# A change to a kernel

A Trainium2 kernel in raw Bass for eight cores. Each change is traced through the code before it is run; then its result is given, and at the end why.

## The inputs

From the reference program:

~~~python
D_MODEL = 1024
BATCH = 8
SEQ = 2048
DEPTH = 2
N_EVEN = (DEPTH + 1) // 2
N_ODD = DEPTH // 2
CONV_DIM = D_MODEL // 2
CONV_WIDTH = 3
HGRN_HEADS = 4
HGRN_EXPAND = 128
HGRN_HEAD_V = (D_MODEL // 2) // HGRN_HEADS
HGRN_KEY_DIM = HGRN_HEADS * HGRN_EXPAND
HGRN_VAL_DIM = HGRN_HEADS * HGRN_HEAD_V
HGRN_CHUNK = 64
EVEN_SPLITS = [CONV_DIM] * 3 + [HGRN_KEY_DIM] * 2 + [HGRN_VAL_DIM] * 2
EVEN_IN = sum(EVEN_SPLITS)
EVEN_MIX = CONV_DIM + HGRN_VAL_DIM
RET_HEADS = 4
RET_HEAD_K = D_MODEL // RET_HEADS
RET_HEAD_V = 2 * RET_HEAD_K
RET_K_DIM = RET_HEADS * RET_HEAD_K
RET_V_DIM = RET_HEADS * RET_HEAD_V
RET_CHUNK = 128
ROPE_BASE = 10000.0
ODD_SPLITS = [RET_K_DIM, RET_K_DIM, RET_V_DIM, RET_V_DIM]
ODD_IN = sum(ODD_SPLITS)
FFN_HIDDEN = -(-(8 * D_MODEL) // (3 * 256)) * 256
EPS = 1e-6
def setup_inputs(seed: int = 0) -> dict:
    key = jax.random.key(seed)
    ks = jax.random.split(key, 16)
    f32 = jnp.float32
    def dense(k, shape, fan_in):
        return jax.random.normal(k, shape, f32) * (fan_in ** -0.5)
    def gain(k, shape):
        return 1.0 + 0.02 * jax.random.normal(k, shape, f32)
    return {
        "x": jax.random.normal(ks[0], (BATCH, SEQ, D_MODEL), f32),
        "positions": jnp.broadcast_to(jnp.arange(SEQ, dtype=jnp.int32), (BATCH, SEQ)),
        "norm_mix_w": gain(ks[1], (DEPTH, D_MODEL)),
        "norm_ffn_w": gain(ks[2], (DEPTH, D_MODEL)),
        "norm_final_w": gain(ks[3], (D_MODEL,)),
        "even_w_in": dense(ks[4], (N_EVEN, D_MODEL, EVEN_IN), D_MODEL),
        "conv_w": dense(ks[5], (N_EVEN, CONV_WIDTH, CONV_DIM), CONV_WIDTH),
        "hgrn_lb_logits": 0.1 * jax.random.normal(ks[6], (N_EVEN + 1, HGRN_KEY_DIM), f32),
        "hgrn_norm_w": gain(ks[7], (N_EVEN, HGRN_VAL_DIM)),
        "even_w_out": dense(ks[8], (N_EVEN, EVEN_MIX, D_MODEL), EVEN_MIX),
        "odd_w_in": dense(ks[9], (N_ODD, D_MODEL, ODD_IN), D_MODEL),
        "ret_norm_w": gain(ks[10], (N_ODD, RET_V_DIM)),
        "odd_w_out": dense(ks[11], (N_ODD, RET_V_DIM, D_MODEL), RET_V_DIM),
        "ffn_w_in": dense(ks[12], (DEPTH, D_MODEL, 2 * FFN_HIDDEN), D_MODEL),
        "ffn_w_out": dense(ks[13], (DEPTH, FFN_HIDDEN, D_MODEL), FFN_HIDDEN),
    }
~~~

## The kernel

This version passes the check below. Parts that the changes do not touch are left out, as marked.

~~~python
import math
import numpy as np
import concourse.bass as bass
import concourse.mybir as mybir
from concourse.bass_utils import run_bass_kernel_spmd
F32 = mybir.dt.float32
BF16 = mybir.dt.bfloat16
I32 = mybir.dt.int32
AF = mybir.ActivationFunctionType
ALU = mybir.AluOpType
D = 1024
KD = 8
FF = 2816
SL = 2048
T = SL // 128
GS = 512
# ... lines 17 to 22 stand in the diff
CW2 = TWO_PI - CW1
ARENA = 16144
# ... lines 25 to 27 left out
HS, HB, LNC = 48, 52, 56
ROPE = 18
EV, F0, RT, F1, FIN = 0, 1, 2, 3, 4
def ffn_groups():
    return [[0, 1], [2, 3, 4], [5, 6, 7], [8, 9, 10]]
# ... lines 33 to 40 left out
    for cp in range(2):
        for i, nm in enumerate("abc"):
# ... lines 43 to 45 left out
    for hh in range(4):
# ... lines 47 to 53 left out
    def ffn(l):
        for grp in ffn_groups():
            for jp in grp:
                in_tile(("ffg", l, jp), ("ffn_w_in", l), [(jp * 256, 256)])
                in_tile(("ffu", l, jp), ("ffn_w_in", l), [(FF + jp * 256, 256)])
            for jp in grp:
                out_tile(("ffo", l, jp), ("ffn_w_out", l), jp * 256)
    ffn(0)
    for hh in range(4):
        in_tile(("rq", hh), ("odd_w_in", 0), [(hh * 256, 256)])
        in_tile(("rk", hh), ("odd_w_in", 0), [(1024 + hh * 256, 256)])
        for i in range(2):
            half_tile(("rv", hh, i), ("odd_w_in", 0), i * 4, 2048 + hh * 512)
        for i in range(2):
            half_tile(("rg", hh, i), ("odd_w_in", 0), i * 4, 4096 + hh * 512)
        out_tile(("ro", hh, 0), ("odd_w_out", 0), hh * 512)
        out_tile(("ro", hh, 1), ("odd_w_out", 0), hh * 512 + 256)
# ... lines 71 to 75 left out
    for i, (tag, kind, (name, l), where) in enumerate(sched):
# ... lines 77 to 96 left out
    def mark(self, ins, *event, by=1):
        self.n += by
        ins.then_inc(self.sem, by)
        self.values[(self.name,) + event] = self.n
        return self.n
    def at(self, *event):
        return self.values.get((self.name,) + event, 1)
class Banks:
    def __init__(self, nc, values):
        self.ps = [nc.psum_tensor("pm%d" % i, [128, 512], F32).__enter__() for i in range(8)]
        self.full = [Signal(nc, "bank_full%d" % i, values) for i in range(8)]
        self.free = [Signal(nc, "bank_free%d" % i, values) for i in range(8)]
        self.where = {}
    def take(self, pe, bank, *use):
        self.where[use] = bank
        pe.wait_ge(self.free[bank], self.full[bank].n)
        return self.ps[bank]
    def fill(self, ins, *use):
        self.full[self.where[use]].mark(ins, *use)
    def release(self, ins, *use):
        ins.then_inc(self.free[self.where[use]].sem, 1)
    def of(self, *use):
        return self.ps[self.where[use]]
    def filled(self, *use):
        b = self.where[use]
        return self.full[b], self.full[b].at(*use)
    def freed(self, *use):
        b = self.where[use]
        return self.free[b], self.full[b].at(*use)
# ... lines 126 to 129 left out
    def wait_ge(self, signal, value):
        if self.past.get(signal.name, 0) < value:
            self.e.wait_ge(signal.sem, value)
            self.past[signal.name] = value
class Norm:
# ... lines 135 to 137 left out
    def step(self):
        n = self.n
        self.n += 1
        if n < T:
            yield ("ms", self.p, n)
        if 1 <= n < T + 1:
            yield ("scale", self.p, n - 1)
        if 3 <= n < T + 3:
            yield ("flip", self.p, n - 3)
    def upto(self, t):
        while self.n < t + 4:
# ... lines 149 to 154 stand in the diff
            for jj in (j - 2, j - 1):
                if 0 <= jj < NJ:
# ... lines 157 to 198 left out
    for i in range(T + 1):
# ... lines 200 to 211 left out
            yield ("out", i)
        if i >= 1:
# ... lines 214 to 267 stand in the diff
        self.t = t
        self.off = 0
        self.top = nelem
    def reset(self, off=0):
        self.off = off
    def f(self, n):
        o = self.off
        self.off += (n + 15) // 16 * 16
        assert self.off <= self.top, (self.off, self.top)
        return self.t[:, o:o + n]
    def b(self, n):
        return self.f((n + 1) // 2).bitcast(BF16)[:, 0:n]
# ... lines 280 to 283 left out
def emit(values):
    nc = bass.Bass("TRN2", target_bir_lowering=False, dynamic_dma_scratch_size=4096)
    dr = {}
    def din(name, shape, dt=F32):
        dr[name] = nc.dram_tensor(name, shape, dt, kind="ExternalInput").ap()
# ... lines 289 to 311 left out
    ident = sbt("ident", [128, 128], BF16)
    cmask = sbt("cmask", [128, 128], F32)
    smask = sbt("smask", [128, 512], F32)
# ... lines 315 to 322 left out
    nst = sbt("nst", [128, 64], F32)
    AR = Arena(sbt("arena", [128, ARENA], F32), ARENA)
# ... lines 325 to 329 left out
    G = AR.f(4 * T).rearrange("p (h c) -> p h c", h=4)
# ... lines 331 to 346 left out
    cosT = AR.f_top(SL)
    sinT = AR.f_top(SL)
# ... lines 349 to 371 stand in the diff
    ot = [AR.f_top(D) for _ in range(NOT)]
    def sig(name):
        return Signal(nc, name, values)
# ... lines 375 to 381 stand in the diff
    u_edge, lg_ok, edge_ok, ex_ok, exp_ok = sig("u_edge"), sig("lg_ok"), sig("edge_ok"), sig("ex_ok"), sig("exp_ok")
    lb_dve, lb_act = sig("lb_dve"), sig("lb_act")
# ... lines 384 to 386 left out
    rot_in, rot_ok, gs_ok, var_ok, rstd_ok = sig("rot_in"), sig("rot_ok"), sig("gs_ok"), sig("var_ok"), sig("rstd_ok")
    stb_ok, ys_ok, rs_ok, ot_ok = sig("stb_ok"), sig("ys_ok"), sig("rs_ok"), sig("ot_ok")
    bk = Banks(nc, values)
    w_done = {}
# ... lines 391 to 393 left out
    def w_at(tag):
        return w_in[slot(tag)], 16 * (windex[tag] // NS + 1)
    def w_cols(tag):
        return ring[:, slot(tag), :].rearrange("p (k c) -> p k c", k=8)
    def w_half(tag):
        return ring[:, slot(tag), :].rearrange("p (k c) -> p k c", k=4)
    def w_rows(tag):
        return ring[:, slot(tag), :].rearrange("p (r c) -> p r c", r=2)
# ... lines 402 to 411 stand in the diff
        def bank2():
            rot["flip"] += 1
            return 6 + (rot["flip"] - 1) % 2
# ... lines 415 to 420 stand in the diff
                mm = eng.matmul(out, lhsT=lhs[i], rhs=rhs[i], start=i == 0, stop=i == n - 1)
            bk.fill(mm, *use)
        def flip(out, src, n, use):
            for k in range(n):
                tr = eng.transpose(out=out[:, k * 128:(k + 1) * 128], in_=src[:, k * 128:(k + 1) * 128], identity=ident[:])
            bk.fill(tr, *use)
        def hn_cols(g):
# ... lines 428 to 440 stand in the diff
            elif s[0] == "conv":
                _, g, cc = s
                pe.wait_ge(*bk.freed("flip", EV, g * TPG + TPG - 1))
                cs = slice((cc % 2) * 128, (cc % 2 + 1) * 128)
                for nm in "acb":
                    w = w_cols((nm, cc // 2))
                    p = bk.take(pe, bank8(), "conv", nm, g, cc)
                    pe.wait_ge(*w_at((nm, cc // 2)))
# ... lines 449 to 503 left out
            elif s[0] == "out":
# ... lines 505 to 520 left out
                if t < T - 1:
                    pk = bk.take(pe, bank8(), "kv", t)
                    pe.wait_ge(*bk.freed("k_flip", t))
                    for hh in range(4):
                        hs_ = slice(hh * 128, (hh + 1) * 128)
                        mm = eng.matmul(pk[:, hs_], lhsT=ktc[t % 2][:, hs_], rhs=V_c[t % 2][:, hs_], start=True, stop=True)
                    bk.fill(mm, "kv", t)
            elif s[0] == "rec_out":
                t = s[1]
                for half in range(2):
                    p = bk.take(pe, bank8(), "rec_out", t, half)
                    pe.wait_ge(*bk.freed("yflip", t))
                    for i in (2, 3):
                        pe.wait_ge(*w_at(("eo", i)))
                        w_done[("eo", i)] = ("rec_out", t, half)
                    project(p[:, :], [mixt[t % 2][:, j, :] for j in range(4)],
# ... lines 537 to 543 stand in the diff
                    w = w_cols((nm, l, jp))
                    p = bk.take(pe, bank6(), nm, l, gi, c, g)
                    pe.wait_ge(*w_at((nm, l, jp)))
                    project(p[:, 0:GS], [w[:, k, cs] for k in range(KD)], hn_cols(g), (nm, l, gi, c, g))
                    w_done[(nm, l, jp)] = (nm, l, gi, c, g)
            elif s[0] == "down":
                _, l, gi, t = s
                grp = ffn_groups()[gi]
                nk = 2 * len(grp)
                for half in range(2):
                    p = bk.take(pe, bank6(), "down", l, gi, t, half)
                    for j in range(nk):
                        pe.wait_ge(*bk.freed("ffu", l, gi, j, t // TPG))
                    for jp in grp:
                        pe.wait_ge(*w_at(("ffo", l, jp)))
                        w_done[("ffo", l, jp)] = ("down", l, gi, t, half)
                    project(p[:, :], [aT[:, j, t * 128:(t + 1) * 128] for j in range(nk)],
# ... lines 561 to 627 stand in the diff
        ident_in.mark(eng.dma_start(out=ident_f[:], in_=dr["c_ident"]), by=16)
        act.wait_ge(lb_dve, lb_dve.at("diff"))
        lb_act.mark(eng.activation(out=small[:, 40:44], in_=small[:, 36:40], func=AF.Sigmoid, scale=1.0), "sig")
        lb_act.mark(eng.activation(out=small[:, 44:48], in_=small[:, 36:40], func=AF.Sigmoid, scale=-1.0), "one_minus")
        act.wait_ge(lb_dve, lb_dve.at("half"))
# ... lines 633 to 639 stand in the diff
                act.wait_ge(*h_ready(p, t))
                if p > EV:
# ... lines 642 to 697 left out
            elif s[0] == "out":
                t = s[1]
                act.wait_ge(*bk.filled("o", t))
# ... lines 701 to 705 left out
            elif s[0] == "yflip":
                t = s[1]
                act.wait_ge(*bk.filled("yflip", t))
                pt = bk.of("yflip", t)[:, :].bitcast(BF16)
# ... lines 710 to 743 stand in the diff
            dve.wait_ge(*bk.filled(*use))
            hs = h[:, t, half * 512:(half + 1) * 512]
            bk.release(eng.tensor_tensor(out=hs, in0=bk.of(*use)[:, :], in1=hs, op=ALU.add), *use)
        dve.wait_ge(ident_in, 16)
        ident_ok.mark(eng.tensor_copy(out=ident[:], in_=ident_f[:]))
        dve.wait_ge(cpk_in, 16)
        lb_dve.mark(eng.tensor_tensor(out=small[:, 36:40], in0=lbl[:, 0:4], in1=lbl[:, 4:8], op=ALU.subtract), "diff")
        dve.wait_ge(lb_act, lb_act.at("one_minus"))
        lb_dve.mark(eng.tensor_scalar(out=small[:, 48:52], in0=small[:, 44:48], scalar1=0.5, scalar2=None, op0=ALU.mult), "half")
        dve.wait_ge(lb_dve, lb_dve.at("half"))
        lb_dve.mark(eng.tensor_tensor(out=small[:, 52:56], in0=small[:, 40:44], in1=small[:, 48:52], op=ALU.add), "bias")
# ... lines 755 to 758 left out
        rt_it = 0
        for s in order:
# ... lines 761 to 814 left out
            elif s[0] == "scores":
# ... lines 816 to 821 left out
                lo = eng.tensor_tensor(out=sT[0:64, :, 0:64], in0=pv[0:64, :, 0:64], in1=cmask[0:64, 0:64].unsqueeze(1).to_broadcast([64, 4, 64]),
# ... lines 823 to 842 left out
            elif s[0] == "y":
# ... lines 844 to 848 left out
                for hh in range(4):
                    hs_ = slice(hh * 128, (hh + 1) * 128)
                    yy = eng.scalar_tensor_tensor(out=y_c[t % 2][:, hs_], in0=po[:, hs_], scalar=hs[:, 8 + hh:9 + hh], in1=gate[t % 2][:, hs_],
                                                  op0=ALU.mult, op1=ALU.mult)
                bk.release(yy, "o", t)
            elif s[0] == "rec_out":
                for half in range(2):
                    dve.wait_ge(*bk.freed("conv_out", s[1], half))
                    h_add(s[1], half, "rec_out", s[1], half)
            elif s[0] == "ffn" and s[1] == 0:
# ... lines 859 to 869 stand in the diff
                _, l, gi, t = s
                for half in range(2):
                    h_add(t, half, "down", l, gi, t, half)
            elif s[0] == "rope" and s[1] < 4 * ROPE:
# ... lines 874 to 904 left out
                else:
# ... lines 906 to 981 stand in the diff
                dve.wait_ge(rs_ok, rs_ok.at(u))
# ... lines 983 to 985 left out
    def pool_program(eng):
        pool = Engine(eng)
        issued, used = 0, set()
        def load_weights(issued):
            while issued < len(wlist) and (issued < NS or issued - NS in used):
                if issued >= NS:
                    pool.wait_ge(*bk.filled(*w_done[wlist[issued - NS][0]]))
# ... lines 993 to 1002 left out
        for s in order:
# ... lines 1004 to 1039 left out
            elif s[0] == "out":
# ... lines 1041 to 1044 left out
                pool.wait_ge(pool_step, pool_step.n)
                head_rs.mark(eng.tensor_tensor(out=hs[:, 8:12], in0=hs[:, 4:8], in1=nst[:, 62:63].to_broadcast([128, 4]), op=ALU.pow), t)
                if t < T - 1:
                    n = t + 1
# ... lines 1049 to 1085 stand in the diff
            x_in[t].mark(eng.dma_start(out=h[:, t, :], in_=xv[:, t, :]), by=16)
        cmask_in.mark(eng.dma_start(out=cmask[:], in_=dr["c_mask"]), by=16)
        smask_in.mark(eng.dma_start(out=smask[:], in_=dr["c_smask"]), by=16)
        gwn_in.mark(eng.dma_start(out=gwn, in_=dr["hgrn_norm_w"].partition_broadcast(128)), by=16)
        for cb in range(4):
            if cb == 0:
                sp.wait_ge(*bk.freed("flip", F0, T - 1))
# ... lines 1093 to 1106 stand in the diff
            out_done[t % NOT].mark(eng.dma_start(out=ov[:, t, :], in_=ot[t % NOT]), by=16)
        for i in range(NOT):
            sp.wait_ge(out_done[i], out_done[i].n)
# ... lines 1110 to 1129 left out
    rv = np.zeros((128, 12))
    for hh in range(4):
# ... lines 1132 to 1168 left out
def kernel(**inputs):
    x = np.asarray(inputs["x"])
    B, SL, _ = x.shape
    if SL not in _CACHE:
# ... lines 1173 to 1177 left out
~~~

## The check

Each version is built for the chip and then run in the instruction-level simulator with its race detector on. The run must end, and the outputs must be finite and agree with the reference within bounds. A version can fail by a data race, a semaphore race, a deadlock, NaN or inf, wrong values, a read of memory that it has not written, or a refusal by the build. The simulator fills memory that was never written with NaN and refuses most reads of bytes that still belong to an earlier tile.

## Change 1, to the kernel above

~~~diff
--- before.py
+++ after.py
@@ -17,6 +17,8 @@
 NG = SL // GS
 TPG = GS // 128
 NJ = 4 * NG
+NT = 4 * T
+NR = 4 * NG
 EPS = 1e-6
 TWO_PI = 2.0 * math.pi
 CW1 = 6.28125
@@ -149,6 +151,7 @@
             yield from self.step()
 def program_steps():
     np0, npf, np1, npg = Norm(EV), Norm(F0), Norm(RT), Norm(F1)
+    count = {"gate_up": 0, "rope": 0}
     def jobs_early(i):
         j = i + 5
         if i % 2 == 1:
@@ -214,54 +217,76 @@
             yield ("rec_out", i - 1)
         yield from jobs_late(i)
     yield ("used", [("hi", 0), ("hi", 1), ("hg", 0), ("hg", 1), ("eo", 2), ("eo", 3)])
-    def ffn(l, norm, hook):
-        side = 0
-        yield ("ffn", l)
+    def gate_up(l, norm, gi, li, jp, ci, g):
+        yield from norm.upto(g * TPG + TPG - 1)
+        yield ("gate_up", l, gi, li * 2 + ci, jp, ci, g, count["gate_up"] % 2)
+        count["gate_up"] += 1
+        if norm.n < T + 3:
+            yield from norm.step()
+        elif l == 0:
+            yield ("rope", count["rope"])
+            count["rope"] += 1
+    def ffn(l, norm, hook, begun=()):
         for gi, grp in enumerate(ffn_groups()):
             for li, jp in enumerate(grp):
-                for ci in range(2):
-                    for g in range(NG):
-                        yield from norm.upto(g * TPG + TPG - 1)
-                        yield ("gate_up", l, gi, li * 2 + ci, jp, ci, g)
-                        if norm.n < T + 3:
-                            yield from norm.step()
-                        elif l == 0:
-                            yield ("rope", side)
-                            side += 1
+                if gi == 0 and li == 0:
+                    where = [(ci, g) for g in range(NG) for ci in range(2)]
+                else:
+                    where = [(ci, g) for ci in range(2) for g in range(NG)]
+                for ci, g in where:
+                    if gi > 0 or li > 0 or g not in begun:
+                        yield from gate_up(l, norm, gi, li, jp, ci, g)
                 yield ("used", [("ffg", l, jp), ("ffu", l, jp)])
             for t in range(T):
                 yield ("down", l, gi, t)
                 if gi == 3:
                     yield from hook(t)
             yield ("used", [("ffo", l, jp) for jp in grp])
-    yield from ffn(0, npf, lambda t: np1.step())
-    for hh in range(4):
-        yield ("head", hh)
-        for which in "qk":
-            for g in range(NG):
-                if hh == 0:
-                    yield from np1.upto(g * TPG + TPG - 1)
-                yield ("rotary", hh, which, g)
-                if hh == 0 and np1.n < T + 3:
-                    yield from np1.step()
-            yield ("used", [("r" + which, hh)])
-        for i in range(T + 3):
-            if hh == 3 and i >= 5:
-                yield from npg.step()
-            if 0 <= i - 3 < T:
-                yield ("ret_flip", hh, i - 3)
-            if i < T:
-                yield ("ret_in", hh, i)
-            if 0 <= i - 3 < T:
-                yield ("ret_out", hh, i - 3, 0)
-            if 0 <= i - 1 < T:
-                yield ("ret_mix", hh, i - 1)
-            if 0 <= i - 3 < T:
-                yield ("ret_out", hh, i - 3, 1)
-        yield ("used", [("rv", hh, 0), ("rv", hh, 1), ("rg", hh, 0), ("rg", hh, 1), ("ro", hh, 0), ("ro", hh, 1)])
+    def rotary(n):
+        r = n + 6
+        if r < 4 * NR:
+            yield ("rotary", r // 4, r % 4)
+            if r % 16 == 15:
+                yield ("used", [("rq", r // 16), ("rk", r // 16)])
+    def before_retention(t):
+        yield from np1.step()
+        if 8 <= t < 14:
+            yield from rotary(t - 14)
+    yield ("ffn", 0)
+    yield from ffn(0, npf, before_retention)
+    yield ("retention",)
+    for n in range(NT + 2):
+        if np1.n < T + 3:
+            yield from np1.step()
+        if n >= NT - T + 3:
+            yield from npg.step()
+        if 1 <= n <= NT:
+            yield ("ret_mix", n - 1)
+        if n < NT:
+            yield ("ret_v", n)
+            yield ("ret_qk", n)
+        if n == NT + 1:
+            for ci in range(2):
+                yield from gate_up(1, npg, 0, 0, 0, ci, 0)
+        if n >= 2:
+            yield ("ret_flip", n - 2)
+        if 1 <= n <= NT:
+            yield ("ret_norm", n - 1)
+        if n < NT:
+            yield ("ret_g", n)
+            if n % T == T - 1:
+                yield ("used", [(nm, n // T, i) for nm in ("rv", "rg") for i in range(2)])
+        if n >= 2:
+            yield ("ret_out", n - 2, 0)
+        yield from rotary(n)
+        if n >= 2:
+            yield ("ret_out", n - 2, 1)
+            if (n - 2) % T == T - 1:
+                yield ("used", [("ro", (n - 2) // T, i) for i in range(2)])
     def final(t):
         yield ("final", t)
-    yield from ffn(1, npg, final)
+    yield ("ffn", 1)
+    yield from ffn(1, npg, final, begun=(0,))
     yield ("final", T)
 class Arena:
     def __init__(self, t, nelem):
@@ -349,23 +374,24 @@
     aT = AR.b(6 * SL).rearrange("p (c s) -> p c s", c=6)
     sgt = [AR.f(GS) for _ in range(2)]
     AR.reset()
-    rvec = AR.f(16)
-    rnw = AR.f(512)
-    qT = AR.b(2 * SL).rearrange("p (a s) -> p a s", a=2)
-    kT = AR.b(2 * SL).rearrange("p (a s) -> p a s", a=2)
-    HG = GS // 2
-    tt2 = AR.f(8 * HG)
-    tt = [[tt2[:, (4 * i + j) * HG:(4 * i + j + 1) * HG] for j in range(4)] for i in range(2)]
-    y1 = tt2[:, 0:512]
+    Ur = AR.f(1024).rearrange("p (a v) -> p a v", a=2)
+    stb = [AR.b(1024).rearrange("p (a v) -> p a v", a=2) for _ in range(2)]
     V_sb = [AR.b(512) for _ in range(2)]
     gsb = [AR.f(512) for _ in range(2)]
     ki_sb = [AR.b(256) for _ in range(2)]
     sT2 = [AR.b(128) for _ in range(2)]
-    Ur = AR.f(1024).rearrange("p (a v) -> p a v", a=2)
-    stb = [AR.b(1024).rearrange("p (a v) -> p a v", a=2) for _ in range(2)]
     bnst = [AR.f(16) for _ in range(2)]
-    y_sb = [AR.b(512) for _ in range(3)]
+    y1 = AR.f(512)
+    y_sb = [AR.b(512) for _ in range(2)]
     yT = [AR.b(512).rearrange("p (j c) -> p j c", j=4) for _ in range(2)]
+    rnw_odd = AR.f(512)
+    assert AR.off <= 3 * SL
+    AR.reset(3 * SL)
+    qT = [AR.b(2 * GS).rearrange("p (a s) -> p a s", a=2) for _ in range(3)]
+    kT = [AR.b(2 * GS).rearrange("p (a s) -> p a s", a=2) for _ in range(3)]
+    tt = [AR.f(GS) for _ in range(4)]
+    rnw = [AR.f(512), rnw_odd]
+    rvec = AR.f(16)
     AR.reset()
     AR.top = ARENA
     fw = AR.f_top(D)
@@ -375,7 +401,8 @@
     x_in = [sig("x_in%d" % t) for t in range(T)]
     w_in = [sig("w_in%d" % s) for s in range(NS)]
     cpk_in, ident_in, cmask_in, smask_in, gwn_in = (sig(n) for n in ("cpk_in", "ident_in", "cmask_in", "smask_in", "gwn_in"))
-    pos_in, rmask_in, rvec_in, rnw_in, fw_in = (sig(n) for n in ("pos_in", "rmask_in", "rvec_in", "rnw_in", "fw_in"))
+    pos_in, rmask_in, rvec_in, fw_in = (sig(n) for n in ("pos_in", "rmask_in", "rvec_in", "fw_in"))
+    rnw_in = [sig("rnw_in%d" % i) for i in range(2)]
     out_done = [sig("out_done%d" % i) for i in range(NOT)]
     dve_step, act_step, pool_step = sig("dve_step"), sig("act_step"), sig("pool_step")
     ident_ok, half_ok, mean_sq, xn_ok = sig("ident_ok"), sig("half_ok"), sig("mean_sq"), sig("xn_ok")
@@ -402,10 +429,10 @@
     def h_ready(p, t):
         if p == EV:
             return x_in[t], 16
-        return bk.freed(*{F0: ("rec_out", t, 1), RT: ("down", 0, 3, t, 1), F1: ("ret_out", 3, t, 1), FIN: ("down", 1, 3, t, 1)}[p])
+        return bk.freed(*{F0: ("rec_out", t, 1), RT: ("down", 0, 3, t, 1), F1: ("ret_out", NT - T + t, 1), FIN: ("down", 1, 3, t, 1)}[p])
     def tensor_program(eng):
         pe = Engine(eng)
-        rot = {"pm": 0, "flip": 0, "any": 0}
+        rot = {"pm": 0, "flip": 0, "any": 0, "ret": 0}
         def bank6():
             rot["pm"] += 1
             return (rot["pm"] - 1) % 6
@@ -415,6 +442,9 @@
         def bank8():
             rot["any"] += 1
             return (rot["any"] - 1) % 8
+        def bank_ret():
+            rot["ret"] += 1
+            return (0, 1, 5)[(rot["ret"] - 1) % 3]
         def project(out, lhs, rhs, use):
             n = len(lhs)
             for i in range(n):
@@ -428,13 +458,13 @@
             return [hnT[:, k, g * GS:(g + 1) * GS] for k in range(KD)]
         def hn_rows(t):
             return [hnT[:, k, t * 128:(t + 1) * 128] for k in range(KD)]
-        even = True
+        stage = "even"
         for s in order:
-            if s[0] == "ffn":
-                even = False
+            if s[0] in ("ffn", "retention"):
+                stage = s[0]
             elif s[0] == "flip":
                 _, p, t = s
-                pt = bk.take(pe, bank8() if even else bank2(), "flip", p, t)
+                pt = bk.take(pe, {"even": bank8, "ffn": bank2, "retention": lambda: 6}[stage](), "flip", p, t)
                 pe.wait_ge(ident_ok, ident_ok.at())
                 pe.wait_ge(xn_ok, xn_ok.at(p, t))
                 flip(pt[:, :].bitcast(BF16), xn[t % NXN][:], KD, ("flip", p, t))
@@ -537,7 +567,7 @@
                             [w_rows(("eo", 2 + j // 2))[:, j % 2, half * 512:(half + 1) * 512] for j in range(4)],
                             ("rec_out", t, half))
             elif s[0] == "gate_up":
-                _, l, gi, c, jp, ci, g = s
+                _, l, gi, c, jp, ci, g, _ = s
                 cs = slice(ci * 128, (ci + 1) * 128)
                 pe.wait_ge(*bk.freed("flip", F0 if l == 0 else F1, g * TPG + TPG - 1))
                 for nm in ("ffg", "ffu"):
@@ -561,67 +591,69 @@
                             [w_rows(("ffo", l, grp[j // 2]))[:, j % 2, half * 512:(half + 1) * 512] for j in range(nk)],
                             ("down", l, gi, t, half))
             elif s[0] == "rotary":
-                _, hh, which, g = s
-                tag = ("r" + which, hh)
-                w = w_cols(tag)
+                _, G_, part = s
+                hh, g = G_ // 4, G_ % 4
+                tag = ("r" + "qk"[part // 2], hh)
                 pe.wait_ge(*bk.freed("flip", RT, g * TPG + TPG - 1))
-                for part in range(2):
-                    p = bk.take(pe, bank6(), "rotary", hh, which, g, part)
-                    pe.wait_ge(*w_at(tag))
-                    project(p[:, 0:GS], [w[:, k, part * 128:(part + 1) * 128] for k in range(KD)], hn_cols(g),
-                            ("rotary", hh, which, g, part))
-                w_done[tag] = ("rotary", hh, which, g, 1)
-            elif s[0] == "ret_in":
-                _, hh, t = s
-                tsl = slice(t * 128, (t + 1) * 128)
-                g = t // TPG
-                for nm, tag, b in (("rV", "rv", 0), ("rG", "rg", 1)):
-                    p = bk.take(pe, b, nm, hh, t)
-                    for i in range(2):
-                        pe.wait_ge(*w_at((tag, hh, i)))
-                        w_done[(tag, hh, i)] = (nm, hh, t)
-                    project(p[:, :], hn_rows(t), [w_half((tag, hh, k // 4))[:, k % 4, :] for k in range(KD)], (nm, hh, t))
-                pt = bk.take(pe, 7, "rk_flip", hh, t)[:, 0:128].bitcast(BF16)
-                pe.wait_ge(rot_ok, rot_ok.at(hh, "k", g, 1))
-                for a in range(2):
-                    tr = eng.transpose(out=pt[:, a * 128:(a + 1) * 128], in_=kT[:, a, tsl], identity=ident[:])
-                bk.fill(tr, "rk_flip", hh, t)
-                ps = bk.take(pe, 6, "r_scores", hh, t)
-                project(ps[:, 0:128], [kT[:, a, tsl] for a in range(2)], [qT[:, a, tsl] for a in range(2)], ("r_scores", hh, t))
+                p = bk.take(pe, bank6() if stage == "ffn" else bank_ret(), "rotary", G_, part)
+                pe.wait_ge(*w_at(tag))
+                w = w_cols(tag)[:, :, (part % 2) * 128:(part % 2 + 1) * 128]
+                project(p[:, 0:GS], [w[:, k, :] for k in range(KD)], hn_cols(g), ("rotary", G_, part))
+                w_done[tag] = ("rotary", G_, part)
+            elif s[0] in ("ret_v", "ret_g"):
+                n = s[1]
+                hh, t = n // T, n % T
+                nm = "rv" if s[0] == "ret_v" else "rg"
+                p = bk.take(pe, bank_ret(), s[0], n)
+                pe.wait_ge(*bk.freed("flip", RT, t))
+                for i in range(2):
+                    pe.wait_ge(*w_at((nm, hh, i)))
+                    w_done[(nm, hh, i)] = (s[0], n)
+                project(p[:, :], hn_rows(t), [w_half((nm, hh, k // 4))[:, k % 4, :] for k in range(KD)], (s[0], n))
+            elif s[0] == "ret_qk":
+                n = s[1]
+                G_, tsl = n // TPG, slice((n % TPG) * 128, (n % TPG + 1) * 128)
+                q_, k_ = qT[G_ % 3], kT[G_ % 3]
+                ps = bk.take(pe, 7, "ret_qk", n)
+                pe.wait_ge(rot_ok, rot_ok.at(G_, 1, 1))
+                if n % T < T - 1:
+                    for a in range(2):
+                        eng.transpose(out=ps[:, 128:256].bitcast(BF16)[:, a * 128:(a + 1) * 128], in_=k_[:, a, tsl], identity=ident[:])
+                project(ps[:, 0:128], [k_[:, a, tsl] for a in range(2)], [q_[:, a, tsl] for a in range(2)], ("ret_qk", n))
             elif s[0] == "ret_mix":
-                _, hh, t = s
-                tsl = slice(t * 128, (t + 1) * 128)
-                po = bk.take(pe, 2, "r_o", hh, t)
-                pe.wait_ge(*bk.freed("r_scores", hh, t))
-                pe.wait_ge(*bk.freed("rV", hh, t))
+                n = s[1]
+                hh, t = n // T, n % T
+                G_, tsl = n // TPG, slice((n % TPG) * 128, (n % TPG + 1) * 128)
+                po = bk.take(pe, 2, "r_o", n)
+                pe.wait_ge(*bk.freed("ret_v", n))
+                pe.wait_ge(*bk.freed("ret_qk", n))
+                mm = eng.matmul(po[:, :], lhsT=sT2[n % 2], rhs=V_sb[n % 2], start=True, stop=t == 0)
                 if t > 0:
-                    pe.wait_ge(stb_ok, stb_ok.at(hh, t - 1))
-                mm = eng.matmul(po[:, :], lhsT=sT2[t % 2], rhs=V_sb[t % 2], start=True, stop=t == 0)
-                if t > 0:
+                    pe.wait_ge(stb_ok, stb_ok.at(n - 1))
                     for a in range(2):
-                        mm = eng.matmul(po[:, :], lhsT=qT[:, a, tsl], rhs=stb[(t - 1) % 2][:, a, :], start=False, stop=a == 1)
-                bk.fill(mm, "r_o", hh, t)
+                        mm = eng.matmul(po[:, :], lhsT=qT[G_ % 3][:, a, tsl], rhs=stb[(n - 1) % 2][:, a, :], start=False, stop=a == 1)
+                bk.fill(mm, "r_o", n)
                 if t < T - 1:
-                    pe.wait_ge(*bk.freed("rk_flip", hh, t))
                     for a in range(2):
-                        pkv = bk.take(pe, 3 + a, "r_kv", hh, t, a)
-                        mm = eng.matmul(pkv[:, :], lhsT=ki_sb[t % 2][:, a * 128:(a + 1) * 128], rhs=V_sb[t % 2], start=True, stop=True)
-                        bk.fill(mm, "r_kv", hh, t, a)
+                        pkv = bk.take(pe, 3 + a, "r_kv", n, a)
+                        mm = eng.matmul(pkv[:, :], lhsT=ki_sb[n % 2][:, a * 128:(a + 1) * 128], rhs=V_sb[n % 2], start=True, stop=True)
+                        bk.fill(mm, "r_kv", n, a)
             elif s[0] == "ret_flip":
-                _, hh, t = s
-                pt = bk.take(pe, 6, "ry_flip", hh, t)[:, 256:512].bitcast(BF16)
-                pe.wait_ge(ys_ok, ys_ok.at(hh, t))
-                flip(pt, y_sb[t % 3], 4, ("ry_flip", hh, t))
+                n = s[1]
+                pt = bk.take(pe, 6, "ry_flip", n)[:, 0:256].bitcast(BF16)
+                pe.wait_ge(ys_ok, ys_ok.at(n))
+                flip(pt, y_sb[n % 2], 4, ("ry_flip", n))
             elif s[0] == "ret_out":
-                _, hh, t, half = s
-                p = bk.take(pe, 5, "ret_out", hh, t, half)
-                pe.wait_ge(*bk.freed("ry_flip", hh, t))
+                _, n, half = s
+                hh = n // T
+                p = bk.take(pe, bank_ret(), "ret_out", n, half)
+                pe.wait_ge(*bk.freed("ry_flip", n))
                 for i in range(2):
                     pe.wait_ge(*w_at(("ro", hh, i)))
-                    w_done[("ro", hh, i)] = ("ret_out", hh, t, half)
-                project(p[:, :], [yT[t % 2][:, j, :] for j in range(4)],
+                    w_done[("ro", hh, i)] = ("ret_out", n, half)
+                project(p[:, :], [yT[n % 2][:, j, :] for j in range(4)],
                         [w_rows(("ro", hh, j // 2))[:, j % 2, half * 512:(half + 1) * 512] for j in range(4)],
-                        ("ret_out", hh, t, half))
+                        ("ret_out", n, half))
     def scalar_program(eng):
         act = Engine(eng)
         cpk_in.mark(eng.dma_start(out=cpk[:], in_=dr["c_small"]), by=16)
@@ -633,7 +665,6 @@
         lb_act.mark(eng.activation(out=small[:, 56:60], in_=small[:, 48:52], func=AF.Ln, scale=1.0), "ln")
         junk_last = (lb_act, 0)
         sgt_last = [None, None]
-        it = 0
         for s in order:
             if s[0] == "ms" or (s[0] == "final" and s[1] < T):
                 p, t = (s[1], s[2]) if s[0] == "ms" else (FIN, s[1])
@@ -710,34 +741,44 @@
                 cp = eng.activation(out=mixt[t % 2], in_=pt[:, 0:512].rearrange("p (h s) -> p h s", h=4), func=AF.Copy, scale=1.0)
                 bk.release(cp, "yflip", t)
             elif s[0] == "gate_up":
-                _, l, gi, c, jp, ci, g = s
+                _, l, gi, c, jp, ci, g, i2 = s
                 act.wait_ge(*bk.filled("ffg", l, gi, c, g))
-                if sgt_last[it % 2]:
-                    act.wait_ge(*bk.freed(*sgt_last[it % 2]))
-                si = eng.activation(out=sgt[it % 2], in_=bk.of("ffg", l, gi, c, g)[:, 0:GS], func=AF.Silu, scale=1.0)
+                if sgt_last[i2]:
+                    act.wait_ge(*bk.freed(*sgt_last[i2]))
+                si = eng.activation(out=sgt[i2], in_=bk.of("ffg", l, gi, c, g)[:, 0:GS], func=AF.Silu, scale=1.0)
                 bk.release(si, "ffg", l, gi, c, g)
-                sgt_last[it % 2] = ("ffu", l, gi, c, g)
-                it += 1
+                sgt_last[i2] = ("ffu", l, gi, c, g)
             elif s[0] == "rope" and s[1] < 4 * ROPE and s[1] % ROPE in (11, 17):
                 n = s[1]
                 cb = n // ROPE
                 act.wait_ge(rope_dve, rope_dve.at(n - 1))
                 to = (sinT if n % ROPE == 11 else cosT)[:, cb * 512:(cb + 1) * 512]
                 rope_sin.mark(eng.activation(out=to, in_=xn[0][:].bitcast(F32), func=AF.Sin, scale=1.0), n)
-            elif s[0] == "ret_in":
-                _, hh, t = s
-                act.wait_ge(*bk.filled("rV", hh, t))
-                bk.release(eng.activation(out=V_sb[t % 2], in_=bk.of("rV", hh, t)[:, :], func=AF.Copy, scale=1.0), "rV", hh, t)
-                act.wait_ge(*bk.filled("rG", hh, t))
-                if (hh, t) >= (0, 2):
-                    act.wait_ge(ys_ok, ys_ok.at(hh if t >= 2 else hh - 1, (t - 2) % T))
-                bk.release(eng.activation(out=gsb[t % 2], in_=bk.of("rG", hh, t)[:, :], func=AF.Silu, scale=1.0), "rG", hh, t)
+            elif s[0] == "ret_v":
+                n = s[1]
+                act.wait_ge(*bk.filled("ret_v", n))
+                bk.release(eng.activation(out=V_sb[n % 2], in_=bk.of("ret_v", n)[:, :], func=AF.Copy, scale=1.0), "ret_v", n)
             elif s[0] == "ret_flip":
-                _, hh, t = s
-                act.wait_ge(*bk.filled("ry_flip", hh, t))
-                pt = bk.of("ry_flip", hh, t)[:, 256:512].bitcast(BF16)
-                cp = eng.activation(out=yT[t % 2], in_=pt.rearrange("p (j c) -> p j c", j=4), func=AF.Copy, scale=1.0)
-                bk.release(cp, "ry_flip", hh, t)
+                n = s[1]
+                act.wait_ge(*bk.filled("ry_flip", n))
+                pt = bk.of("ry_flip", n)[:, 0:256].bitcast(BF16)
+                cp = eng.activation(out=yT[n % 2], in_=pt.rearrange("p (j c) -> p j c", j=4), func=AF.Copy, scale=1.0)
+                bk.release(cp, "ry_flip", n)
+            elif s[0] == "ret_norm":
+                n = s[1]
+                bn = bnst[n % 2]
+                act.wait_ge(*bk.filled("r_o", n))
+                act.wait_ge(rstd_ok, rstd_ok.at(n))
+                if n > 0:
+                    act.wait_ge(ys_ok, ys_ok.at(n - 1))
+                yy = eng.activation(out=y1, in_=bk.of("r_o", n)[:, :], func=AF.Identity, scale=bn[:, 11:12], bias=bn[:, 12:13])
+                bk.release(yy, "r_o", n)
+            elif s[0] == "ret_g":
+                n = s[1]
+                act.wait_ge(*bk.filled("ret_g", n))
+                if n >= 2:
+                    act.wait_ge(ys_ok, ys_ok.at(n - 2))
+                bk.release(eng.activation(out=gsb[n % 2], in_=bk.of("ret_g", n)[:, :], func=AF.Silu, scale=1.0), "ret_g", n)
     def vector_program(eng):
         dve = Engine(eng)
         def h_add(t, half, *use):
@@ -859,11 +900,10 @@
                 dve.wait_ge(qt_ok, qt_ok.at(NJ - 1))
                 dve.wait_ge(gate_ok, gate_ok.at(T - 1))
             elif s[0] == "gate_up":
-                _, l, gi, c, jp, ci, g = s
+                _, l, gi, c, jp, ci, g, i2 = s
                 use = ("ffu", l, gi, c, g)
                 dve.wait_ge(*bk.filled(*use))
                 dve.wait_ge(*bk.freed("ffg", l, gi, c, g))
-                i2 = (((sum(len(x) for x in ffn_groups()[:gi]) * 2 + c) * NG) + g) % 2
                 up = eng.tensor_tensor(out=aT[:, c, g * GS:(g + 1) * GS], in0=bk.of(*use)[:, 0:GS], in1=sgt[i2], op=ALU.mult)
                 bk.release(up, *use)
             elif s[0] == "down":
@@ -906,76 +946,63 @@
                     op = eng.tensor_tensor(out=tA, in0=tA, in1=tB, op=ALU.add)
                 rope_dve.mark(op, n)
             elif s[0] == "rotary":
-                _, hh, which, g = s
-                pA, pB = bk.of("rotary", hh, which, g, 0), bk.of("rotary", hh, which, g, 1)
+                _, G_, part = s
+                p = bk.of("rotary", G_, part)
+                al = slice((G_ % 4) * GS, (G_ % 4 + 1) * GS)
                 dve.wait_ge(rope_sin, rope_sin.n)
-                for hf in range(2):
-                    cl = slice(hf * HG, (hf + 1) * HG)
-                    al = slice(g * GS + hf * HG, g * GS + (hf + 1) * HG)
-                    t_ = tt[rt_it % 2]
-                    dve.wait_ge(*bk.filled("rotary", hh, which, g, 0))
-                    if rt_it >= 2:
-                        dve.wait_ge(rot_ok, 2 * (rt_it - 1))
-                    elif hh > 0:
-                        raise AssertionError
-                    eng.tensor_tensor(out=t_[0], in0=pA[:, cl], in1=cosT[:, al], op=ALU.mult)
-                    dve.wait_ge(*bk.filled("rotary", hh, which, g, 1))
-                    rot_in.mark(eng.tensor_tensor(out=t_[1], in0=pB[:, cl], in1=sinT[:, al], op=ALU.mult), rt_it, 0)
-                    x3 = eng.tensor_tensor(out=t_[2], in0=pA[:, cl], in1=sinT[:, al], op=ALU.mult)
-                    if hf == 1:
-                        bk.release(x3, "rotary", hh, which, g, 0)
-                    x4 = eng.tensor_tensor(out=t_[3], in0=pB[:, cl], in1=cosT[:, al], op=ALU.mult)
-                    if hf == 0:
-                        rot_in.mark(x4, rt_it, 1)
-                    else:
-                        bk.release(x4, "rotary", hh, which, g, 1)
-                    rt_it += 1
-            elif s[0] == "ret_in":
-                _, hh, t = s
+                if G_ == 0 and part == 0:
+                    dve.wait_ge(*bk.freed("ffu", 0, 3, 5, NG - 1))
+                dve.wait_ge(*bk.filled("rotary", G_, part))
+                if part % 2 == 0:
+                    if G_ > 0 or part > 0:
+                        dve.wait_ge(rot_ok, rot_ok.at(G_ if part else G_ - 1, 0 if part else 1, 1))
+                    eng.tensor_tensor(out=tt[0], in0=p[:, :], in1=cosT[:, al], op=ALU.mult)
+                    bk.release(eng.tensor_tensor(out=tt[2], in0=p[:, :], in1=sinT[:, al], op=ALU.mult), "rotary", G_, part)
+                else:
+                    rot_in.mark(eng.tensor_tensor(out=tt[1], in0=p[:, :], in1=sinT[:, al], op=ALU.mult), G_, part // 2)
+                    bk.release(eng.tensor_tensor(out=tt[3], in0=p[:, :], in1=cosT[:, al], op=ALU.mult), "rotary", G_, part)
+            elif s[0] == "ret_qk":
+                n = s[1]
+                hh = n // T
+                ps = bk.of("ret_qk", n)
                 dve.wait_ge(rvec_in, 16)
                 dve.wait_ge(rmask_in, 16)
-                dve.wait_ge(*bk.filled("rk_flip", hh, t))
-                pt = bk.of("rk_flip", hh, t)[:, 0:128].bitcast(BF16)
-                ki = eng.tensor_scalar(out=ki_sb[t % 2], in0=pt[:, 0:256], scalar1=rvec[:, 8 + hh:9 + hh], scalar2=None, op0=ALU.mult)
-                bk.release(ki, "rk_flip", hh, t)
-                dve.wait_ge(*bk.filled("r_scores", hh, t))
-                sc = eng.tensor_tensor(out=sT2[t % 2], in0=bk.of("r_scores", hh, t)[:, 0:128], in1=smask[:, hh * 128:(hh + 1) * 128], op=ALU.mult)
-                bk.release(sc, "r_scores", hh, t)
+                dve.wait_ge(*bk.filled("ret_qk", n))
+                if n % T < T - 1:
+                    eng.tensor_scalar(out=ki_sb[n % 2], in0=ps[:, 128:256].bitcast(BF16), scalar1=rvec[:, 8 + hh:9 + hh], scalar2=None, op0=ALU.mult)
+                sc = eng.tensor_tensor(out=sT2[n % 2], in0=ps[:, 0:128], in1=smask[:, hh * 128:(hh + 1) * 128], op=ALU.mult)
+                bk.release(sc, "ret_qk", n)
             elif s[0] == "ret_mix":
-                _, hh, t = s
+                n = s[1]
+                hh, t = n // T, n % T
                 gC = (1.0 - 2.0 ** (-5 - hh)) ** 128
-                po, bn = bk.of("r_o", hh, t), bnst[t % 2]
-                dve.wait_ge(*bk.filled("r_o", hh, t))
+                po, bn = bk.of("r_o", n), bnst[n % 2]
+                dve.wait_ge(*bk.filled("r_o", n))
+                if n >= 2:
+                    dve.wait_ge(*bk.freed("r_o", n - 2))
                 dve_step.mark(eng.bn_stats(out=bn[:, 0:6], in_=po[:, :]))
                 dve.wait_ge(dve_step, dve_step.n)
                 dve_step.mark(eng.bn_aggr(out=bn[:, 8:10], in_=bn[:, 0:6]))
                 dve.wait_ge(dve_step, dve_step.n)
-                var_ok.mark(eng.tensor_scalar(out=bn[:, 10:11], in0=bn[:, 9:10], scalar1=rvec[:, 4 + hh:5 + hh], scalar2=None, op0=ALU.add), hh, t)
+                var_ok.mark(eng.tensor_scalar(out=bn[:, 10:11], in0=bn[:, 9:10], scalar1=rvec[:, 4 + hh:5 + hh], scalar2=None, op0=ALU.add), n)
                 if t < T - 1:
                     for a in range(2):
-                        dve.wait_ge(*bk.filled("r_kv", hh, t, a))
-                        pkv = bk.of("r_kv", hh, t, a)
+                        dve.wait_ge(*bk.filled("r_kv", n, a))
+                        pkv = bk.of("r_kv", n, a)
                         if t == 0:
                             if hh > 0:
-                                dve.wait_ge(stb_ok, stb_ok.at(hh - 1, T - 2))
+                                dve.wait_ge(stb_ok, stb_ok.at(n - 2))
                             up = eng.tensor_copy(out=Ur[:, a, :], in_=pkv[:, :])
                         else:
-                            dve.wait_ge(*bk.freed("r_kv", hh, t - 1, a))
-                            dve.wait_ge(stb_ok, stb_ok.at(hh, t - 1))
+                            dve.wait_ge(*bk.freed("r_kv", n - 1, a))
+                            dve.wait_ge(stb_ok, stb_ok.at(n - 1))
                             up = eng.scalar_tensor_tensor(out=Ur[:, a, :], in0=Ur[:, a, :], scalar=gC, in1=pkv[:, :], op0=ALU.mult, op1=ALU.add)
-                        bk.release(up, "r_kv", hh, t, a)
-                dve.wait_ge(rstd_ok, rstd_ok.at(hh, t))
-                if t > 0:
-                    dve.wait_ge(ys_ok, ys_ok.at(hh, t - 1))
-                else:
-                    dve.wait_ge(rot_ok, rot_ok.at(hh, "k", NG - 1, 1))
-                yy = eng.tensor_scalar(out=y1, in0=po[:, :], scalar1=bn[:, 8:9], scalar2=bn[:, 11:12], op0=ALU.subtract, op1=ALU.mult)
-                bk.release(yy, "r_o", hh, t)
+                        bk.release(up, "r_kv", n, a)
             elif s[0] == "ret_out":
-                _, hh, t, half = s
-                if hh > 0:
-                    dve.wait_ge(*bk.freed("ret_out", hh - 1, t, half))
-                h_add(t, half, "ret_out", hh, t, half)
+                _, n, half = s
+                if n >= T:
+                    dve.wait_ge(*bk.freed("ret_out", n - T, half))
+                h_add(n % T, half, "ret_out", n, half)
             elif s[0] == "final" and s[1] >= 1:
                 u = s[1] - 1
                 dve.wait_ge(fw_in, 16)
@@ -1049,37 +1076,39 @@
                     pool.wait_ge(*bk.freed("kv", t))
                     pool.wait_ge(gexp_ok, gexp_ok.at(4 * (n // TPG) + 2))
                     st_ok.mark(eng.tensor_tensor(out=st4[n % 2], in0=U4[:, :, :], in1=G[:, :, n:n + 1].to_broadcast([128, 4, 128]), op=ALU.mult), n)
-            elif s[0] == "rotary":
-                _, hh, which, g = s
-                dst = qT if which == "q" else kT
-                for hf in range(2):
-                    al = slice(g * GS + hf * HG, g * GS + (hf + 1) * HG)
-                    it = rot_ok.n // 2
-                    t_ = tt[it % 2]
-                    pool.wait_ge(rot_in, rot_in.at(it, 0))
-                    rot_ok.mark(eng.tensor_tensor(out=dst[:, 0, al], in0=t_[0], in1=t_[1], op=ALU.subtract))
-                    if hf == 0:
-                        pool.wait_ge(rot_in, rot_in.at(it, 1))
-                    else:
-                        pool.wait_ge(*bk.freed("rotary", hh, which, g, 1))
-                    rot_ok.mark(eng.tensor_tensor(out=dst[:, 1, al], in0=t_[2], in1=t_[3], op=ALU.add), hh, which, g, hf)
-            elif s[0] == "ret_in":
-                _, hh, t = s
-                pool.wait_ge(rnw_in, 16 * (hh + 1))
-                pool.wait_ge(*bk.freed("rG", hh, t))
-                gs_ok.mark(eng.tensor_tensor(out=gsb[t % 2], in0=gsb[t % 2], in1=rnw, op=ALU.mult), hh, t)
+            elif s[0] == "rotary" and s[2] % 2 == 1:
+                _, G_, part = s
+                dst = (qT if part == 1 else kT)[G_ % 3]
+                if G_ >= 3:
+                    pool.wait_ge(*bk.filled("r_o", 4 * G_ - 9))
+                pool.wait_ge(rot_in, rot_in.at(G_, part // 2))
+                rot_ok.mark(eng.tensor_tensor(out=dst[:, 0, :], in0=tt[0], in1=tt[1], op=ALU.subtract), G_, part // 2, 0)
+                pool.wait_ge(*bk.freed("rotary", G_, part))
+                rot_ok.mark(eng.tensor_tensor(out=dst[:, 1, :], in0=tt[2], in1=tt[3], op=ALU.add), G_, part // 2, 1)
             elif s[0] == "ret_mix":
-                _, hh, t = s
+                n = s[1]
+                hh, t = n // T, n % T
                 gC = (1.0 - 2.0 ** (-5 - hh)) ** 128
-                bn = bnst[t % 2]
-                pool.wait_ge(var_ok, var_ok.at(hh, t))
-                rstd_ok.mark(eng.tensor_tensor(out=bn[:, 11:12], in0=bn[:, 10:11], in1=nst[:, 62:63], op=ALU.pow), hh, t)
+                bn = bnst[n % 2]
+                pool.wait_ge(var_ok, var_ok.at(n))
+                pool_step.mark(eng.tensor_tensor(out=bn[:, 11:12], in0=bn[:, 10:11], in1=nst[:, 62:63], op=ALU.pow))
+                pool.wait_ge(pool_step, pool_step.n)
+                rstd_ok.mark(eng.tensor_scalar(out=bn[:, 12:13], in0=bn[:, 8:9], scalar1=bn[:, 11:12], scalar2=-1.0, op0=ALU.mult, op1=ALU.mult), n)
                 if t < T - 1:
-                    pool.wait_ge(*bk.freed("r_kv", hh, t, 1))
-                    stb_ok.mark(eng.tensor_scalar(out=stb[t % 2], in0=Ur[:, :, :], scalar1=gC, scalar2=1.0, op0=ALU.mult, op1=ALU.mult), hh, t)
-                pool.wait_ge(*bk.freed("r_o", hh, t))
-                pool.wait_ge(gs_ok, gs_ok.at(hh, t))
-                ys_ok.mark(eng.tensor_tensor(out=y_sb[t % 3], in0=y1, in1=gsb[t % 2], op=ALU.mult), hh, t)
+                    pool.wait_ge(*bk.freed("r_kv", n, 1))
+                    stb_ok.mark(eng.tensor_scalar(out=stb[n % 2], in0=Ur[:, :, :], scalar1=gC, scalar2=1.0, op0=ALU.mult, op1=ALU.mult), n)
+            elif s[0] == "ret_norm":
+                n = s[1]
+                pool.wait_ge(*bk.freed("r_o", n))
+                pool.wait_ge(gs_ok, gs_ok.at(n))
+                if n >= 2:
+                    pool.wait_ge(*bk.filled("ry_flip", n - 2))
+                ys_ok.mark(eng.tensor_tensor(out=y_sb[n % 2], in0=y1, in1=gsb[n % 2], op=ALU.mult), n)
+            elif s[0] == "ret_g":
+                n = s[1]
+                pool.wait_ge(rnw_in[n // T % 2], 16 * (n // T // 2 + 1))
+                pool.wait_ge(*bk.freed("ret_g", n))
+                gs_ok.mark(eng.tensor_tensor(out=gsb[n % 2], in0=gsb[n % 2], in1=rnw[n // T % 2], op=ALU.mult), n)
     def sync_program(eng):
         sp = Engine(eng)
         for t in range(T):
@@ -1093,14 +1122,15 @@
             else:
                 sp.wait_ge(rope_sin, rope_sin.at(cb * ROPE - 1))
             pos_in.mark(eng.dma_start(out=xn[1][:].bitcast(I32), in_=dr["positions"][:, cb * 512:(cb + 1) * 512].partition_broadcast(128)), by=16)
-        sp.wait_ge(*bk.freed("down", 0, 3, T - 1, 1))
         rmask_in.mark(eng.dma_start(out=smask[:], in_=dr["c_rmask"]), by=16)
         rvec_in.mark(eng.dma_start(out=rvec[:, 0:12], in_=dr["c_rvec"]), by=16)
         for hh in range(4):
-            if hh > 0:
-                sp.wait_ge(gs_ok, gs_ok.at(hh - 1, T - 1))
-            rnw_in.mark(eng.dma_start(out=rnw, in_=dr["ret_norm_w"][:, hh * 512:(hh + 1) * 512].partition_broadcast(128)), by=16)
-        sp.wait_ge(*bk.freed("rotary", 3, "k", NG - 1, 1))
+            if hh == 1:
+                sp.wait_ge(*bk.freed("down", 0, 3, T - 1, 1))
+            elif hh > 1:
+                sp.wait_ge(gs_ok, gs_ok.at((hh - 1) * T - 1))
+            rnw_in[hh % 2].mark(eng.dma_start(out=rnw[hh % 2], in_=dr["ret_norm_w"][:, hh * 512:(hh + 1) * 512].partition_broadcast(128)), by=16)
+        sp.wait_ge(*bk.freed("rotary", NR - 1, 3))
         fw_in.mark(eng.dma_start(out=fw, in_=dr["norm_final_w"].partition_broadcast(128)), by=16)
         for t in range(T):
             sp.wait_ge(ot_ok, ot_ok.at(t))
~~~

### Trace

1. Hunks in order.
 - Constants: `NT = 4 * T` = 64 and `NR = 4 * NG` = 16.
 - Schedule: `gate_up` becomes a helper that also steps the norm. The four heads are flattened into tiles n = 0..63, with rotary work spread between them.
 - Schedule, end of retention: two layer-1 `gate_up` steps move into the trip n = NT + 1.
 - Arena: retention buffers below 3*SL; three-slot `qT`/`kT`, `tt`, `rnw[0]` and `rvec` above it.
 - Signals: `rnw_in` becomes two.
 - `h_ready` for F1 now names `("ret_out", NT - T + t, 1)`.
 - PE: `bank_ret` rotates banks 0, 1, 5; flips use bank 6 in retention; `ret_qk` uses bank 7, r_o bank 2 and r_kv banks 3 and 4.
 - ACT: takes over `y1` in `ret_norm`; sgt is indexed by the event.
 - DVE: full-width rotary, merged `ret_qk`, no `y1`.
 - Pool: the -mean*rstd bias, rotary combine and gate.
 - Sync: rmask and rvec are loaded earlier; `rnw` alternates.

2. Arena space, in fp32 elements. Lower part: Ur 1024, stb 1024, V_sb 512, gsb 1024, ki_sb 256, sT2 128, bnst 32, y1 512, y_sb 512, yT 512, rnw_odd 512. The sum is 6048, and `assert AR.off <= 3 * SL` allows 6144. Upper part from 6144: qT to 7680, kT to 9216, tt to 11264, rnw[0] to 11776, rvec to 11792. With cosT and sinT taken from the top of 16144, the limit is at most 12048. Lines 331 to 346 are left out, so whether something else lowers the top is not shown.

3. Does early rotary trample FFN 0? aT occupies 0..6144 and sgt 6144..7168, so sgt[0] is qT[0] and sgt[1] is qT[1]. Six rotary parts run in the hook at t = 8..13, touching tt, qT[0], kT[0] and qT[1]. DVE waits `bk.freed("ffu", 0, 3, 5, NG - 1)`, the last sgt read of layer 0. Pool writes qT only after `rot_in`, which follows that wait. The overlap is ordered.

4. Are the flips there before the early rotary? At t = 8 np1 has made steps 0..8, so flips 0..5 exist, and G_ = 0 needs flip 3. At t = 12 flips reach 9, and G_ = 1 needs 7. In retention, n = 2 starts G_ = 2 (needs 11, flip 15 is out), and n = 6 starts G_ = 3 (needs 15). All names exist in `where` before PE asks.

5. Slot reuse of qT and kT. G_ = 3 overwrites slot 0 after `bk.filled("r_o", 4 * G_ - 9)` = r_o 3, the last tile of G_ = 0. The `ret_qk` reads of tile 3 stand before that on PE, where the Trainium skill's TensorE page says matmuls complete in program order. For G_ = 15 the wait is r_o 51, tile 3 of G_ = 12. This closes.

6. Two-slot buffers.
 - sT2, ki_sb and V_sb for n are written after PE fills `ret_qk` n or `ret_v` n, both behind `ret_mix` n - 1, so the readers at n - 2 are done.
 - bnst: DVE waits for r_o n - 2 freed, which is ACT's use of `bn[:, 11:13]`; Pool's reads precede `rstd_ok`.
 - y1: ACT waits `ys_ok` n - 1.
 - y_sb: Pool waits for `ry_flip` n - 2 filled.
 - gsb: ACT waits `ys_ok` n - 2.
 - rnw[0] for head 2 waits `gs_ok` 15, and rnw[1] for head 3 waits `gs_ok` 31.

 No unordered pair appears here.

7. New operands. Pool's `pow` and `tensor_scalar` touch only SBUF. ACT reads r_o from PSUM with per-partition scale and bias written by Pool before `rstd_ok`. The bias is -mean*rstd, so y1 is (x - mean)*rstd as before. These are legal and finite.

8. Norm steps at the end of retention. `npg.step()` runs for n >= NT - T + 3 = 51. At n = 51 it yields ms tile 0, whose h needs ret_out 48, yielded at n = 50. In general step k = n - 51 needs ret_out n - 3, yielded one trip before. At n = 64, k = 13 needs ret_out 61, yielded at n = 63. At n = 65, k = 14 needs ret_out 62, yielded at n = 64. After that `npg.n` is 15.

9. The same trip n = 65 then goes on to `for ci in range(2): yield from gate_up(1, npg, 0, 0, 0, ci, 0)`. `upto(3)` does nothing, since 15 >= 7. The helper yields the gate_up and then meets `if norm.n < T + 3: yield from norm.step()`. 15 < 19, so step k = 15 is taken. Its first line is `if n < T: yield ("ms", self.p, n)`, and 15 < 16, so ("ms", F1, 15) enters the order here. Is tile 15 of h finished by then? The tile needs ret_out 63, while `ret_flip` 63 and both `ret_out` 63 steps are yielded later in this very trip.

10. Following it on the engines. For ("ms", F1, 15) ACT runs `act.wait_ge(*h_ready(p, t))`, that is `bk.freed("ret_out", 63, 1)`. That release is DVE's `h_add` after PE fills ret_out 63 half 1. PE first waits `bk.freed("ry_flip", 63)`. That release is ACT's copy into yT under `ret_flip` 63, which comes after ms 15 in ACT's own stream. ACT waits on DVE, DVE on PE, PE on ACT. PE does reach `ret_flip` 63 only if the second gate_up and flips 12 and 13 let it through, which cannot help, since only ACT can release ry_flip.

11. Could anything have moved npg, so that ms 15 falls elsewhere? npg is stepped only in this loop, in this helper and in the later ffn(1). With T = 16 the count of 15 is exact. The line building `order` is left out, but the printed PE, ACT, DVE and Pool programs all iterate `for s in order`, and no printed line reorders steps per engine.

12. Early aT writes: c = 0, g = 0 covers elements 0..255 (Ur) and c = 1 covers 1024..1279 (stb[0]). Their last users precede r_o 63, which waits `stb_ok` 62, so they add no race. The weight ring refill depends on NS, which is not printed.

13. Weighing. No race was found on the printed lines before the end of retention. The cycle ACT ms 15, DVE ret_out 63, PE ry_flip 63, ACT ret_flip 63 holds on every schedule. The forecast is a deadlock in the last trip of the retention loop.

Verdict before the run: it deadlocks (chance of passing: 4 in 100).

### Result

The version deadlocked.

~~~text
DeadlockException: Deadlock detected!
simulate(): machine quiescent with 5 timeline(s) still parked — deadlock:
  Core 0: DVE waits for ACT, ACT waits for DVE.
  Core 0: DVE is stuck at I-16311 (EventSemaphore, just before kernel.py:907): bank_free0 (Sem185) is 192 and must be >= 193. ACT I-12822 (Activation, kernel.py:748) would add 1, but comes 5 instructions after I-12817, where ACT is stuck; 51 more instructions would add to it.
  Core 0: ACT is stuck at I-12817 (EventSemaphore, just before kernel.py:675): bank_free1 (Sem186) is 192 and must be >= 194. DVE I-16312 (TensorTensor, kernel.py:907) would add 1, but comes 1 instruction after I-16311, where DVE is stuck; 51 more instructions would add to it.
  Core 0: SP is stuck at I-18726 (EventSemaphore, just before kernel.py:1137): ot_ok (Sem176) is 0 and must be >= 1. DVE I-16784 (TensorScalarPtr, kernel.py:1012) would add 1, but comes 473 instructions after I-16311, where DVE is stuck; 15 more instructions would add to it.
  Core 0: PE is stuck at I-8680 (EventSemaphore, just before kernel.py:455): bank_free6 (Sem191) is 123 and must be >= 124. ACT I-12824 (Activation, kernel.py:765) would add 1, but comes 7 instructions after I-12817, where ACT is stuck; 2 more instructions would add to it.
  Core 0: PL is stuck at I-18573 (EventSemaphore, just before kernel.py:1026): mean_sq (Sem147) is 63 and must be >= 64. ACT I-12820 (Activation, kernel.py:675) would add 1, but comes 3 instructions after I-12817, where ACT is stuck; 16 more instructions would add to it.
~~~

## Trying a fix

Steps 9 and 10 found it. ACT at line 675 is ms 15's wait for ret_out 63 (bank_free1, 194). DVE at 907 waits for bank_free0, 193: the second gate_up's Silu, ACT I-12822, queued behind ms 15. PE at 455 is likely at ret_flip 63, waiting for flip 13's copy.

~~~diff
--- before.py
+++ after.py
@@ -218,9 +218,9 @@
         yield from jobs_late(i)
     yield ("used", [("hi", 0), ("hi", 1), ("hg", 0), ("hg", 1), ("eo", 2), ("eo", 3)])
-    def gate_up(l, norm, gi, li, jp, ci, g):
+    def gate_up(l, norm, gi, li, jp, ci, g, advance=True):
         yield from norm.upto(g * TPG + TPG - 1)
         yield ("gate_up", l, gi, li * 2 + ci, jp, ci, g, count["gate_up"] % 2)
         count["gate_up"] += 1
-        if norm.n < T + 3:
+        if advance and norm.n < T + 3:
             yield from norm.step()
         elif l == 0:
@@ -268,5 +268,5 @@
         if n == NT + 1:
             for ci in range(2):
-                yield from gate_up(1, npg, 0, 0, 0, ci, 0)
+                yield from gate_up(1, npg, 0, 0, 0, ci, 0, False)
         if n >= 2:
             yield ("ret_flip", n - 2)
~~~

The two early projections stay, but npg stops at 15, so ms 15 comes in ffn(1), behind both ret_out 63 steps. Flips 0 to 11 are then out, enough for g = 1 and 2; upto(15) brings the rest before g = 3. The early aT and sgt writes follow r_o 63 on PE. The risk is layer 1 and the final norm, which the deadlock hid, with left-out ring and norm lines. Chance of passing: 86 in 100.

The patched version passed the check.

The run confirms that keeping `npg.n` at 15 through the two early gate_ups removes the deadlock, and that layer 1 and the final norm pass behind it; the patched version was not run on a chip. This cures the fault. Both early gate_ups stay in place; only the two norm steps between and after them move into `ffn(1)`. The try was wrong that `upto(15)` brings the rest: the four gate_ups of g = 1 and g = 2 each advance `npg` once, which takes steps 15 to 18 and yields flips 12 to 15, so `npg.n` is 19 and `upto(15)` yields nothing before g = 3. Yielding the pair after `("ret_out", 63, 1)` would be another place to mend, untried. That PE stood at `ret_flip` 63 rests on left-out lines.

## Why change 1 failed

The deciding rule is from code and message: a stream's wait must not need an instruction that is queued behind it. The Trainium skill's debugging page lists unsatisfiable semaphore waits among the causes of a hang, and its PSUM page gives the ScalarE and VectorE queues as strict FIFO, so a chip would be expected to hang as well (not run). Before the change, layer 1's gate_ups, and the norm steps tied to them, came only after the whole retention loop.

The trace in hindsight. The forecast before the first run was right. Step 9 decided it: tile 15's ms falls before ret_out 63.

The loop in steps 10 and 13 through PE `ry_flip` 63 exists in the code, but the message shows a shorter one that the trace did not name: DVE stops at the second gate_up, before it reaches ret_out 63.

Step 12 is false in "Their last users precede r_o 63": 62 % 2 = 0, so the matmul of r_o 63 itself reads stb[0]. The write is still ordered, because that matmul precedes the early gate_up on PE. Step 12 also skips sgt[0], which is qT[0], the slot of G_ = 15; the same PE order covers it.

Steps 2, 11 and 12 rested partly on left-out lines. The patched version's pass settles the doubts on space and ring refill there.

To carry over. When compute steps are moved ahead into another phase through a helper that also advances a side pipeline, count that pipeline's index at the new call and check that nothing its wait needs, directly or through the streams of other engines, is queued behind that wait in its own stream.
